# A change to a kernel

A Trainium2 kernel in Tile. Each change is traced through the code before it is run; then its result is given, and at the end why.

## The inputs

From the reference program:

~~~python
D_MODEL = 1024
BATCH = 1
SEQ = 512
DEPTH = 1
N_META = 16
CHUNK = 128
ROPE_BASE = 10000.0
EPS = 1e-6
MLA_HEADS = 8
MLA_Q_LORA = 384
MLA_KV_LORA = 256
MLA_NOPE = 64
MLA_ROPE = 32
MLA_V = 64
MLA_QK = MLA_NOPE + MLA_ROPE
RET_HEADS = 8
RET_DK = 64
RET_DV = 128
PEER_HEADS = 8
PEER_NKEYS = 128
PEER_EXPERTS = PEER_NKEYS * PEER_NKEYS
PEER_DQ = 128
PEER_TOPK = 16
PEER_BLOCK = 256
IN_SIZES = (MLA_Q_LORA, MLA_KV_LORA, MLA_ROPE, RET_HEADS * RET_DK, RET_HEADS * RET_DK,
            RET_HEADS * RET_DV, RET_HEADS * RET_DV, D_MODEL, D_MODEL)
IN_WIDTH = sum(IN_SIZES)
POOL_WINDOWS = (2, 4, 8, 16)
POOL_GROUPS = len(POOL_WINDOWS)
POOL_WIDTH = D_MODEL // 2
POOL_GW = POOL_WIDTH // POOL_GROUPS
N_HEADS = 16
HEAD_DIM = 64
N_KV_GROUPS = 2
HPG = N_HEADS // N_KV_GROUPS
NSA_WIDTH = N_HEADS * HEAD_DIM
KV_WIDTH = N_KV_GROUPS * HEAD_DIM
CMP_LEN = 32
CMP_STRIDE = 16
CMP_HIDDEN = 256
SEL_BLOCK = 64
N_SEL = 16
WINDOW = 512
Q_BLOCK = 64
SEL_BONUS = 1e4
NEG_INF = -1e30
def setup_inputs(seed=0):
    out = dict(first_inputs(seed))
    for name, value in second_inputs(seed + 1).items():
        if name != "x":
            out[name + "_2"] = value
    return out
def setup_inputs(seed=0):
    import zlib
    import numpy as np
    out = dict(_drawn_inputs(seed))
    spreads = {}
    factors = {'g_q_lora': 7.112,
     'g_kv_lora': 6.195,
     'g_qk_q': 7.521,
     'g_qk_k': 6.839,
     'g_ret_gn': 24.659,
     'pe_k_2': 57.013,
     'pe_v_2': 36.078,
     'g_ffn': 7.332,
     'norm_mix_2': 7.263,
     'pool_scale_2': 4.249,
     'w_ck1_2': 5.246,
     'w_ck2_2': 5.031,
     'norm_mlp_2': 3.056}
    for name, (base, spread) in spreads.items():
        noise = np.random.default_rng([zlib.crc32(name.encode()), seed]).standard_normal(out[name].shape)
        drawn = base * np.exp(spread * noise) if base else spread * noise
        out[name] = __import__('jax').numpy.asarray(drawn.astype(out[name].dtype))
    for name, factor in factors.items():
        out[name] = (out[name] * factor).astype(out[name].dtype)
    return out
~~~

## The kernel

This version passes the check below. Parts that the changes do not touch are left out, as marked.

~~~python
import math
from contextlib import ExitStack
import numpy as np
import concourse.bass as bass
import concourse.tile as tile
from concourse import mybir
F32 = mybir.dt.float32
F32R = mybir.dt.float32r
U32 = mybir.dt.uint32
I32 = mybir.dt.int32
AF = mybir.ActivationFunctionType
OP = mybir.AluOpType
AX = mybir.AxisListType
P = 128
T = 512
M = 16
L = T + M
NT = T // P
D = 1024
KD = D // P
EPS = 1e-6
NEG = -1e30
GT = 3
TD = 3 * P
TB = 16
NTB = TD // TB
SLOT = 8 * L
def _chunks(w, width):
    k, n = w.shape
    a = w.reshape(k // P, P, n // width, width).transpose(2, 1, 0, 3)
    return np.ascontiguousarray(a).reshape(n // width, P, (k // P) * width)
def _cols(v):
    return np.ascontiguousarray(np.asarray(v).reshape(-1, P).T)
def _rope_tab(pos, half, base=10000.0):
    inv = (np.float32(base) ** (-np.arange(half, dtype=np.float32) / np.float32(half))).astype(np.float32)
    ang = pos.astype(np.float32)[:, None] * inv[None, :]
    return np.cos(ang).astype(np.float32), np.sin(ang).astype(np.float32)
def _constants():
    f = np.float32
    ident = np.eye(P, dtype=f)
# ... lines 41 to 76 left out
C_ID, C_MASK, C_TRI, C_IOTA, C_INV, C_ONE, C_CMP = 0, 128, 640, 768, 896, 960, 964
R_MLA, R_NSA, R_CMP = 0, 320, 832
def _layout(i):
# ... lines 80 to 103 left out
    a["v_rows"] = np.ascontiguousarray(i["peer_v"][0])
    a["gcol"] = np.ascontiguousarray(np.concatenate([
        _cols(i["g_mix"][0]), _cols(i["g_q_lora"][0]), _cols(i["g_kv_lora"][0]), _cols(i["g_ffn"][0]),
        _cols(i["norm_mix_2"][0]), _cols(i["norm_mlp_2"][0]), _cols(i["norm_final_2"]),
# ... lines 108 to 117 left out
    a["w_pool"] = np.ascontiguousarray(i["w_pool_2"][0].transpose(1, 0, 2)).reshape(P, 512)
    pe = np.stack([i["pe_k_2"][0], i["pe_v_2"][0]], 0)
    pe = pe.transpose(2, 0, 1).reshape(64, 64)
    a["pe"] = np.ascontiguousarray(np.concatenate([pe, pe], 0))
# ... lines 122 to 132 left out
    a["w_f2"] = np.concatenate([_chunks(f2[b * 1024:(b + 1) * 1024], 256) for b in range(4)], 0)
    return a
G_MIX, G_QL, G_KVL, G_FFN, G_MIX2, G_MLP2, G_FIN, G_POOL = 0, 8, 11, 13, 21, 29, 37, 45
def build(tc, A, OUT, tap=None):
    nc = tc.nc
    es = ExitStack()
    V, S, G, TE = nc.vector, nc.scalar, nc.gpsimd, nc.tensor
    if tap is None:
        tap = lambda *a: None
    def pool(name, bufs=1, stack=es, **kw):
        return stack.enter_context(tc.tile_pool(name=name, bufs=bufs, **kw))
    cp = pool("cst")
    dp = pool("dram", space=bass.MemoryType.DRAM)
    banks = {}
    def psum(tag, n, stack):
        banks[tag] = (pool("psum" + tag, stack=stack, space=bass.MemoryType.PSUM, reuse_waits="tile"), n)
    def bank(tag, name):
        p, n = banks[tag]
        return p.tile([P, 512], F32, name=name, tag=tag, bufs=n)
    def mmps(name="mm"):
        return bank("mm", name)
    def tpps(name="tp"):
        return bank("tp", name)
    cst = cp.tile([P, 964 + NT * 64], F32, name="cstt")
    nc.sync.dma_start(cst, A["cst"])
    gcol = cp.tile([P, 49], F32, name="gcolt")
    nc.sync.dma_start(gcol, A["gcol"])
    rope = cp.tile([P, 960], F32, name="ropet")
    nc.sync.dma_start(rope, A["rope"])
    eps = cp.tile([P, 1], F32, name="epst")
    V.memset(eps, EPS)
    ident = cst[:, C_ID:C_ID + P]
    iota = cst[:, C_IOTA:C_IOTA + P]
    ones = cst[:, C_ONE:C_ONE + 1]
    flip = [0]
    def split(src, hi, lo, lo_eng=None):
        S.copy(hi, src)
        (lo_eng or V).tensor_tensor(lo, src, hi.bitcast(F32), op=OP.subtract)
    wts = {}
    def weight_pool(stack, words=2048, tag="w", bufs=2):
        wts[tag] = (pool("wts" + tag, stack=stack), words, bufs)
    def weights(ap, n, lo_pool=3, tag="w"):
        wp, words, bufs = wts[tag]
        raw = wp.tile([P, words], F32, name=tag + "r", bufs=bufs)
        nc.sync.dma_start(raw[:, :n], ap)
        hi = wp.tile([P, words], F32R, name=tag + "h", bufs=2)
        lo = wp.tile([P, words], F32R, name=tag + "l", bufs=2)
        flip[0] += 1
        if isinstance(lo_pool, int):
            lo_pool = V if flip[0] % lo_pool else G
        split(raw[:, :n], hi[:, :n], lo[:, :n], lo_pool)
        return hi, lo
    def kview(pair, kt, width):
        return tuple(t[:, :kt * width].rearrange("p (k c) -> p k c", k=kt) for t in pair)
    def mm3(out, l, r, first, last):
        (lh, ll), (rh, rl) = l, r
        TE.matmul(out, lh, rh, start=first, stop=False)
        TE.matmul(out, lh, rl, start=False, stop=False)
        TE.matmul(out, ll, rh, start=False, stop=last)
    def fm(out, w, act, c0, t0, n, kt=KD):
        for k in range(kt):
            mm3(out, (w[0][:, k, c0:c0 + P], w[1][:, k, c0:c0 + P]),
                (act[0][k][:, t0:t0 + n], act[1][k][:, t0:t0 + n]), k == 0, k == kt - 1)
    def tm(out, w, act, c0, n, t0, m, kt=KD):
        for k in range(kt):
            mm3(out, (act[0][k][:, t0:t0 + m], act[1][k][:, t0:t0 + m]),
                (w[0][:, k, c0:c0 + n], w[1][:, k, c0:c0 + n]), k == 0, k == kt - 1)
    def toks(n):
        return [(t, t * P, min(P, n - t * P)) for t in range((n + P - 1) // P)]
    def rstd_cols(sqs, n, width, out):
        ps = tpps(name="ssq")
        for t, t0, m in toks(n):
            for k, s in enumerate(sqs):
                TE.matmul(ps[:m, t:t + 1], s[:, t0:t0 + m], ones, start=k == 0, stop=k == len(sqs) - 1)
        for a, b, m in ((0, NT, P),) + (((NT, NT + 1, M),) if n > T else ()):
            S.activation(out[:m, a:b], ps[:m, a:b], AF.Sqrt, scale=1.0 / width, bias=eps[:m])
            V.reciprocal(out[:m, a:b], out[:m, a:b])
    def ks(t):
        return [t[:, k] for k in range(t.shape[1])]
    def norm_fm(src, n, g0, put, sq, xn, row):
        for k in range(KD):
            S.activation(sq[:, k, :n], src[:, k, :n], AF.Square)
        col = cp.tile([P, 8], F32, name="ncol", bufs=2)
        rstd_cols(ks(sq), n, D, col)
        ps = tpps(name="nb")
        for t, t0, m in toks(T):
            TE.matmul(ps[:, t0:t0 + m], col[:m, t:t + 1].to_broadcast([m, P]), ident, start=True, stop=True)
        S.copy(row[:, :T], ps)
        if n > T:
            ps = tpps(name="nb")
            TE.matmul(ps[:, :M], col[:M, NT:NT + 1].to_broadcast([M, P]), ident[:M, :M], start=True, stop=True)
            S.copy(row[:, T:n], ps[:, :M])
        for k in range(KD):
            V.scalar_tensor_tensor(xn[:, k, :n], src[:, k, :n], gcol[:, g0 + k:g0 + k + 1], row[:, :n],
                                   op0=OP.mult, op1=OP.mult)
            put(k, xn[:, k, :n])
    def put_split(hi, lo):
        def f(k, x):
            split(x, hi[k], lo[k], G if k % 3 == 2 else V)
        return f
    def rope_op(dst, src, c, sn, sp, shape, tp, add=None):
        m, h, w = shape
        hf = w // 2
        a = tp.tile([P, 256], F32, name="ropea", bufs=2)
        b = tp.tile([P, 256], F32, name="ropeb", bufs=2)
        a = a[:m, :h * w].rearrange("p (h d) -> p h d", h=h)
        b = b[:m, :h * w].rearrange("p (h d) -> p h d", h=h)
        if len(c) == 1:
            V.tensor_tensor(a, src, c[0], op=OP.mult)
        else:
            V.tensor_tensor(a[:, :, :hf], src[:, :, :hf], c[0], op=OP.mult)
            V.tensor_tensor(a[:, :, hf:], src[:, :, hf:], c[1], op=OP.mult)
        V.tensor_tensor(b[:, :, :hf], src[:, :, hf:], sn, op=OP.mult)
        V.tensor_tensor(b[:, :, hf:], src[:, :, :hf], sp, op=OP.mult)
        (add or G).tensor_tensor(dst, a, b, op=OP.add)
    def rope_tab(off, w, m, h):
        hf = w // 2
        c = rope[:m, off:off + w][:, None, :].to_broadcast([m, h, w])
        sn = rope[:m, off + w:off + w + hf][:, None, :].to_broadcast([m, h, hf])
        sp = rope[:m, off + w + hf:off + 2 * w][:, None, :].to_broadcast([m, h, hf])
        return (c,), sn, sp
    def big(pool_, name, dt=F32, words=SLOT):
        return pool_.tile([P, words], dt, name=name, tag="s")
    def two(tp, name="t2", dt=F32):
        return tp.tile([P, L], dt, name=name, tag="t2")
    h1 = cp.tile([P, KD, L], F32, name="h1")
    st = ExitStack()
    psum("mm", 6, st)
    psum("tp", 2, st)
    weight_pool(st)
    sp_ = pool("slots", bufs=6, stack=st)
    t2 = pool("mtwo", bufs=10, stack=st)
    tp = pool("mtmp", stack=st)
    tap("norm1")
    src = A["hT"].rearrange("p (k t) -> p k t", k=KD)
    for k in range(0, KD, 2):
        nc.sync.dma_start(h1[:, k:k + 2], src[:, k:k + 2])
    hn = tuple(ks(big(sp_, n, F32R).rearrange("p (k t) -> p k t", k=KD)) for n in ("hnh", "hnl"))
    gqk = tp.tile([P, 192], F32, name="gqkt")
    nc.sync.dma_start(gqk, A["gqk"].to_broadcast([P, 192]))
    norm_fm(h1, L, G_MIX, put_split(*hn), big(sp_, "sq").rearrange("p (k t) -> p k t", k=KD),
            big(sp_, "xn").rearrange("p (k t) -> p k t", k=KD), two(t2))
    tap("latent")
    def latent(t, wname, kt, g0, n, cols, pieces, rst):
        c = tuple(t[:, j * kt * n:(j + 1) * kt * n].rearrange("p (k t) -> p k t", k=kt) for j in range(2))
        sqs = []
        for k in range(kt):
            if k * P % cols == 0:
                w = kview(weights(A[wname][k * P // cols], KD * cols), KD, cols)
            s = two(t2)
            for a, b in pieces:
                ps = mmps()
                fm(ps[:, :b - a], w, hn, k * P % cols, a, b - a)
                g = gcol[:, g0 + k:g0 + k + 1]
                S.activation(c[0][:, k, a:b], ps[:, :b - a], AF.Copy, scale=g)
                V.scalar_tensor_tensor(c[1][:, k, a:b], ps[:, :b - a], g, c[0][:, k, a:b].bitcast(F32),
                                       op0=OP.mult, op1=OP.subtract)
                S.activation(s[:, a:b], ps[:, :b - a], AF.Square)
            sqs.append(s)
        rstd_cols(sqs, n, kt * P, rst)
        return tuple(map(ks, c))
    rq = tp.tile([P, 8], F32, name="rq")
    rkv = tp.tile([P, 8], F32, name="rkv")
    cq = latent(big(sp_, "cq", F32R), "w_cq", 3, G_QL, T, 128, ((0, T),), rq)
    ckv = latent(big(sp_, "ckv", F32R), "w_ckv", 2, G_KVL, L, 256, ((0, L // 2), (L // 2, L)), rkv)
    wk = two(t2)
    nc.sync.dma_start(wk[:, :KD * 32], A["w_kpe"][0])
    wkh, wkl = two(t2, "wkh", F32R), two(t2, "wkl", F32R)
    split(wk[:, :KD * 32], wkh[:, :KD * 32], wkl[:, :KD * 32])
    wkp = kview((wkh, wkl), KD, 32)
    kpe = tp.tile([P, 5, 32], F32, name="kpe")
    ssp = tp.tile([P, 8], F32, name="ssp")
    for t, t0, m in toks(L):
        ps = tpps(name="kpp")
        tm(ps[:m, :32], wkp, hn, 0, 32, t0, m)
        x = tp.tile([P, 2, 32], F32, name="kpx", bufs=2)
        S.activation(x[:m, 0], ps[:m, :32], AF.Square, accum_out=ssp[:m, t:t + 1])
        V.tensor_tensor(x[:m, 1], ps[:m, :32], gqk[:m, 160:192], op=OP.mult)
        rope_op(kpe[:m, t:t + 1], x[:m, 1:2], *rope_tab(R_MLA + 64 * t, 32, m, 1), (m, 1, 32), tp)
    tap("mlaq")
    qT = big(sp_, "qT").rearrange("p (h t) -> p h t", h=8)
    kT = big(sp_, "kT").rearrange("p (h t) -> p h t", h=8)
    ssq = tp.tile([P, NT, 8], F32, name="ssqq")
    for c in range(2):
        w = kview(weights(A["w_uq"][c], 3 * 384), 3, 384)
        for t, t0, m in toks(T):
# ... lines 319 to 321 left out
            s = two(t2)
            S.activation(s[:, :384], ps[:, :384], AF.Square)
            V.tensor_reduce(ssq[:, t, 4 * c:4 * c + 4], s[:, :384].rearrange("p (h d) -> p h d", h=4),
                            axis=AX.X, op=OP.add)
            q = two(t2)[:, :384].rearrange("p (h d) -> p h d", h=4)
            V.tensor_tensor(q[:, :, :64], pq[:, :, :64], gqk[:, None, :64].to_broadcast([P, 4, 64]), op=OP.mult)
            x = tp.tile([P, 4, 32], F32, name="qx", bufs=2)
# ... lines 329 to 334 left out
    sc = tp.tile([P, NT, 8], F32, name="scq")
    r2 = tp.tile([P, NT], F32, name="r2")
    V.tensor_tensor(r2, rq[:, :NT], rq[:, :NT], op=OP.mult)
    V.tensor_tensor(sc, ssq, r2[:, :, None].to_broadcast([P, NT, 8]), op=OP.mult)
    S.activation(sc, sc, AF.Sqrt, scale=1.0 / 96, bias=eps)
# ... lines 340 to 346 left out
    for t, t0, m in toks(L):
        for c in range(2):
# ... lines 349 to 357 left out
            rk = tp.tile([P, 4], F32, name="rk", bufs=2)[:m]
# ... lines 359 to 381 left out
    for i, t0, _ in toks(T):
        n = (i + 1) * P
        mx = tp.tile([P, 5, 8], F32, name="mx", bufs=2)
# ... lines 385 to 387 left out
        sm = tp.tile([P, 8, M], F32, name="sm", bufs=2)
# ... lines 389 to 416 left out
        pmt = tp.tile([P, P], F32, name="pmt", bufs=2)
        V.tensor_copy(pmt, pt[:, :P])
        TE.matmul(po, pmt, vm, start=False, stop=True, skip_group_check=True)
# ... lines 420 to 450 left out
        for t, t0, m in toks(L):
# ... lines 452 to 457 left out
    wst = tp.tile([P, 4, P], F32, name="wst")
    def state_add(k_, v_, m, first):
        for j in range(4):
            ps = tpps(name="kvp")
            TE.matmul(ps[:, :256], k_[:m, j * P:(j + 1) * P], v_(j)[:m], start=True, stop=True)
            for s in range(2):
                a, b = wst[s * 64:(s + 1) * 64, j], ps[s * 64:(s + 1) * 64, s * P:(s + 1) * P]
                if first:
                    V.tensor_copy(a, b)
                else:
                    V.tensor_tensor(a, b, a, op=OP.add)
    state_add(rkm, lambda j: rvm[j // 2][:, (j % 2) * 256:(j % 2 + 1) * 256], M, True)
    for t, t0, _ in toks(T):
# ... lines 471 to 478 left out
        for b in range(2):
            r = slice(b * 64, b * 64 + 64)
            ps = mmps()
            for j in range(4):
                TE.matmul(ps[:, j * P:(j + 1) * P], xT[1][r, j], xT[0][r, j], start=True, stop=True)
            sT = two(t2)[:, :512].rearrange("p (h c) -> p h c", h=4)
            V.tensor_tensor(sT, ps.rearrange("p (h c) -> p h c", h=4),
                            cst[:, None, C_TRI:C_TRI + P].to_broadcast([P, 4, P]), op=OP.mult)
            py = mmps()
            for j in range(4):
                o = py[:, j * P:(j + 1) * P]
                TE.matmul(o, sT[:, j], rv[:, t, (2 * j + b) * P:(2 * j + b + 1) * P], start=True, stop=False)
                TE.matmul(o, xT[0][r, j], wst[r, j], start=False, stop=True)
            st6 = tp.tile([P, 4, 6], F32, name="st6", bufs=2)
            mv = tp.tile([P, 4, 2], F32, name="mv", bufs=2)
# ... lines 494 to 496 left out
            rs = tp.tile([P, 4], F32, name="rs", bufs=2)
# ... lines 498 to 500 left out
            for j in range(4):
                V.tensor_scalar(y[:, t, (2 * j + b) * P:(2 * j + b + 1) * P], py[:, j * P:(j + 1) * P],
                                mv[:, j, 0:1], rs[:, j:j + 1], op0=OP.subtract, op1=OP.mult)
        if t + 1 < NT:
            state_add(rqk[1][:, t], lambda j: rv[:, t, j * 256:(j + 1) * 256], P, False)
    tap("retgate")
    for c in range(4):
        w = kview(weights(A["w_rg"][c], KD * 256), KD, 256)
        ggn = tp.tile([P, 256], F32, name="ggnt", bufs=2)
        nc.sync.dma_start(ggn, A["ggn"][:, c * 256:(c + 1) * 256].to_broadcast([P, 256]))
        for t, t0, m in toks(T):
            ps = mmps()
            tm(ps[:, :256], w, hn, 0, 256, t0, m)
            th = two(t2)[:, :256]
            S.activation(th, ps[:, :256], AF.Tanh, scale=0.5)
# ... lines 516 to 519 left out
    tap("y", y)
    yv_ = tuple(big(sp_, n, F32R)[:, :KD * T].rearrange("p (k t) -> p k t", k=KD) for n in ("yrh", "yrl"))
    yrT = tuple(map(ks, yv_))
    for t, t0, _ in toks(T):
        for c in range(2):
            pt = tpps()
            for j in range(4):
                TE.transpose(pt[:, j * P:(j + 1) * P], y[:, t, (4 * c + j) * P:(4 * c + j + 1) * P], ident)
            split(pt.rearrange("p (k t) -> p k t", k=4), yv_[0][:, 4 * c:4 * c + 4, t0:t0 + P],
                  yv_[1][:, 4 * c:4 * c + 4, t0:t0 + P])
    tap("merge1")
    def gated(wb, act, wg, act_g, kt):
        w = kview(weights(wg, KD * 256), KD, 256)
        th = []
        for j in range(2):
            ps = mmps()
            fm(ps, w, act_g, j * P, 0, T)
            x = two(t2)[:, :T]
            S.activation(x, ps, AF.Tanh, scale=0.5)
            th.append(x)
        w = kview(weights(wb, kt * 256), kt, 256)
        r = []
        for j in range(2):
            ps = mmps()
            fm(ps, w, act, j * P, 0, T, kt)
            V.scalar_tensor_tensor(th[j], th[j], 1.0, ps, op0=OP.add, op1=OP.mult)
            r.append(th[j])
        return r
    mg = (ks(big(sp_, "mgh", F32R)[:, :KD * T].rearrange("p (k t) -> p k t", k=KD)),
          [two(t2, "mgl", F32R)[:, :T] for _ in range(KD)])
    def merged(a, b, mg, d):
        G.tensor_tensor(a, a, b, op=OP.add)
        S.activation(mg[0][d], a, AF.Copy, scale=0.5)
        V.scalar_tensor_tensor(mg[1][d], a, 0.5, mg[0][d].bitcast(F32), op0=OP.mult, op1=OP.subtract)
    for c in range(4):
        a = gated(A["w_mla"][c], oT, A["w_za"][c], hn, 4)
        b = gated(A["w_ret"][c], yrT, A["w_zr"][c], hn, KD)
        for j in range(2):
            merged(a[j], b[j], mg, 2 * c + j)
    for c in range(4):
        w = kview(weights(A["w_mix"][c], KD * 256), KD, 256)
        for j in range(2):
            ps = mmps()
            fm(ps, w, mg, j * P, 0, T)
            hv = h1[:, 2 * c + j, :T]
            V.tensor_tensor(hv, ps, hv, op=OP.add)
    st.close()
    tap("h1", h1)
    tap("pnorm")
    st = ExitStack()
    psum("pu", 2, st)
    sts = ExitStack()
    psum("mm", 4, sts)
    psum("tp", 2, sts)
    tp = pool("ptmp", stack=st)
    weight_pool(st, 1024, "u")
    xs_ = tuple(tp.tile([P, KD, T], F32R, name=n) for n in ("xfh", "xfl"))
    xs = tuple(map(ks, xs_))
    xg = tp.tile([P, D], F32, name="xg")
    stn = ExitStack()
    tn = pool("ntmp", stack=stn)
    def put(k, x):
        split(x, xs[0][k], xs[1][k], G if k % 3 == 2 else V)
        pt = tpps()
        TE.transpose(pt[:, :P], x[:, GT * P:(GT + 1) * P], ident)
        S.copy(xg[:, k * P:(k + 1) * P], pt[:, :P])
    norm_fm(h1, T, G_FFN, put, tn.tile([P, KD, T], F32, name="sq"), tn.tile([P, KD, T], F32, name="xn"),
            tn.tile([P, T], F32, name="nrow"))
    stn.close()
    stn = ExitStack()
    tn = pool("ntmp2", stack=stn)
    tap("xfh", xs_[0]), tap("xfl", xs_[1])
    tap("pq")
    keys = tn.tile([P, P], F32, name="keyst")
    nc.sync.dma_start(keys, A["keys"])
    pq = tn.tile([P, 8, T], F32, name="pq")
    for j in range(8):
        w = kview(weights(A["w_pq"][j], KD * P, tag="u"), KD, P)
        ps = mmps()
        fm(ps, w, xs, 0, 0, T)
        S.copy(pq[:, j], ps)
    def top16(vals, idx, src, scratch):
        V.max(vals[:, 0:8], src)
        V.max_index(idx[:, 0:8], vals[:, 0:8], src)
        V.match_replace(scratch, vals[:, 0:8], src, -3e38)
        V.max(vals[:, 8:16], scratch)
        V.max_index(idx[:, 8:16], vals[:, 8:16], scratch)
    AHEAD = 32
    acts, done_u = {}, []
    def front(e):
        u = kview(weights(A["u_T"][e], D, G, "u"), KD, P)
        ps = bank("pu", "pu")
        fm(ps[:, :TD], u, xs, 0, 0, TD)
        acts[e] = tp.tile([P, TD], F32, name="act", bufs=AHEAD + 2)
        S.activation(acts[e], ps[:, :TD], AF.Gelu)
        done_u.append(e)
    tap("topk")
    ROWS = ((0, 1, 16), (1, 1, 8), (2, 1, 5), (3, 1, 4), (4, 1, 3), (5, 3, 2), (8, 8, 1))
    starts = [0, 16, 24, 29, 33, 36, 38, 40, 42]
    gd = dp.tile([NTB, P, P * TB], F32, name="gates")
    eg = tp.tile([P, 128], I32, name="eg")
    gg = tp.tile([P, 128], F32, name="gg")
    def topk(t, t0):
        val = tn.tile([P, 2, 8, 16], F32, name="tval", bufs=1)
        idx = tn.tile([P, 2, 8, 16], U32, name="tidx", bufs=1)
        for c in range(2):
            for b in range(2):
                ps = mmps()
                for h in range(4):
                    TE.matmul(ps[:, h * P:(h + 1) * P], pq[b * 64:b * 64 + 64, 4 * c + h, t0:t0 + P],
                              keys[b * 64:b * 64 + 64], start=True, stop=True)
                for h in range(4):
                    sc_ = tn.tile([P, P], F32, name="tscr", bufs=2)
                    top16(val[:, b, 4 * c + h], idx[:, b, 4 * c + h], ps[:, h * P:(h + 1) * P], sc_)
        cand = tn.tile([P, 8, 50], F32, name="cand", bufs=1)
# ... lines 635 to 640 left out
        sel = tn.tile([P, 8, 16], F32, name="sel", bufs=1)
        pos = tn.tile([P, 8, 16], U32, name="pos", bufs=1)
        for h in range(8):
            sc_ = tn.tile([P, P], F32, name="tscr", bufs=2)
            top16(sel[:, h], pos[:, h], cand[:, h], sc_[:, :50])
        gate = tn.tile([P, 8, 16], F32, name="gate", bufs=1)
        V.tensor_tensor(gate, sel, sel[:, :, 0:1].to_broadcast([P, 8, 16]), op=OP.subtract)
        S.activation(gate, gate, AF.Exp)
        gs = tn.tile([P, 8], F32, name="gs", bufs=1)
        V.tensor_reduce(gs, gate, axis=AX.X, op=OP.add)
        V.reciprocal(gs, gs)
        V.tensor_tensor(gate, gate, gs[:, :, None].to_broadcast([P, 8, 16]), op=OP.mult)
        pf = tn.tile([P, 128], F32, name="pf", bufs=1)
        V.tensor_copy(pf, pos.rearrange("p h j -> p (h j)"))
        af = tn.tile([P, 128], F32, name="af", bufs=1)
        bf = tn.tile([P, 128], F32, name="bf", bufs=1)
        V.tensor_scalar(af, pf, 42.0, 0.0, op0=OP.subtract, op1=OP.max)
        V.tensor_copy(bf, pf)
        for r in range(1, 9):
            x = tn.tile([P, 128], F32, name="rk1", bufs=2)
# ... lines 661 to 663 left out
        x = tn.tile([P, 128], F32, name="rk1", bufs=2)
        V.tensor_scalar(x, pf, 42.0, 0.0, op0=OP.subtract, op1=OP.max)
        V.tensor_tensor(bf, bf, x, op=OP.subtract)
        idf = tn.tile([P, 2, 128], F32, name="idf", bufs=1)
        V.tensor_copy(idf, idx.rearrange("p b h j -> p b (h j)"))
        ef = tn.tile([P, 2, 128], F32, name="ef", bufs=1)
        for b, rk_ in ((0, af), (1, bf)):
            iv = idf[:, b].rearrange("p (h r) -> p h r", h=8)
            for c in range(2):
                r_ = rk_[:, 64 * c:64 * c + 64, None]
                oh = tn.tile([P, 64, 16], F32, name="oh", bufs=1)
# ... lines 675 to 679 left out
                V.tensor_reduce(ef[:, b, 64 * c:64 * c + 64], oh, axis=AX.X, op=OP.add)
        if t == GT:
            V.scalar_tensor_tensor(ef[:, 0], ef[:, 0], float(P), ef[:, 1], op0=OP.mult, op1=OP.add)
            V.tensor_copy(eg, ef[:, 0])
            V.tensor_copy(gg, gate.rearrange("p h j -> p (h j)"))
            return
        pt = tpps()
        TE.transpose(pt[:, 0:P], ef[:, 0], ident)
        TE.transpose(pt[:, P:2 * P], ef[:, 1], ident)
        TE.transpose(pt[:, 2 * P:3 * P], gate.rearrange("p h j -> p (h j)"), ident)
        eT = tn.tile([P, 3, P], F32, name="eT", bufs=2)
        V.tensor_copy(eT, pt[:, :3 * P].rearrange("p (a t) -> p a t", a=3))
        for b0 in range(0, P, TB):
            stg = tn.tile([P, P, TB], F32, name="stg", bufs=2)
            for q0 in range(0, TB, 4):
                a1 = tn.tile([P, 2, 4, P], F32, name="oh12", bufs=2)
# ... lines 696 to 699 left out
                                eT[:, 2, b0 + q0:b0 + q0 + 4, None].to_broadcast([P, 4, P]), op=OP.mult)
                ps = mmps()
                for q in range(4):
                    TE.matmul(ps[:, q * P:(q + 1) * P], a1[:, 1, q], a1[:, 0, q], start=True, stop=True)
                S.copy(stg[:, :, q0:q0 + 4], ps.rearrange("p (q e) -> p e q", q=4))
            nc.sync.dma_start(gd[(t0 + b0) // TB], stg.rearrange("p e t -> p (e t)"))
    for t, t0, _ in toks(T):
        topk(t, t0)
    tap("eg", eg), tap("gg", gg)
    tap("ahead")
    while len(done_u) < AHEAD:
        front(len(done_u))
    stn.close()
    sts.close()
    tap("dense")
    tg = pool("gtmp", stack=st)
    weight_pool(st, 1024, "v")
    psum("py", 6, st)
    ag = tg.tile([P, 128], F32, name="ag")
    yg = tg.tile([P, D], F32, name="yg")
    py = [bank("py", f"py{j}") for j in range(6)]
    def gather(src, k):
        r = tg.tile([P, D], F32, name="row", bufs=4)
        G.indirect_dma_start(out=r, out_offset=None, in_=src,
                             in_offset=bass.IndirectOffsetOnAxis(ap=eg[:, k:k + 1], axis=0))
        return r
    def g_u(k):
        r = gather(A["u_rows"], k)
        V.scalar_tensor_tensor(r, r, 1.0, xg, op0=OP.mult, op1=OP.mult, accum_out=ag[:, k:k + 1])
        if k == 127:
            S.activation(ag, ag, AF.Gelu)
            V.tensor_tensor(ag, ag, gg, op=OP.mult)
    def g_v(k):
        r = gather(A["v_rows"], k)
        if k == 0:
            V.tensor_scalar(yg, r, ag[:, 0:1], None, op0=OP.mult)
        else:
            V.scalar_tensor_tensor(yg, r, ag[:, k:k + 1], yg, op0=OP.mult, op1=OP.add)
    NE = 4
    def back(e):
        if e % NE == 0:
            back.g = tg.tile([P, NTB, NE * TB], F32, name="gin", bufs=2)
            nc.sync.dma_start(back.g, gd[:, :, e * TB:(e + NE) * TB].rearrange("b p x -> p b x"))
        v = weights(A["v_rows"][e * P:(e + 1) * P], D, V, "v")
        a = acts.pop(e)
        av = a.rearrange("p (b t) -> p b t", b=NTB)
        V.tensor_tensor(av, av, back.g[:, :, (e % NE) * TB:(e % NE + 1) * TB], op=OP.mult)
        ah = tg.tile([P, TD], F32R, name="ah", bufs=2)
        al = tg.tile([P, TD], F32R, name="al", bufs=2)
# ... lines 749 to 753 left out
    with tc.manual_schedule(engines={mybir.EngineType.Pool}):
        for e in range(P):
            u1 = AHEAD + (e + 1) * (P - AHEAD) // P
            while len(done_u) < u1:
                front(len(done_u))
            back(e)
            for k in (2 * e, 2 * e + 1):
                g_u(k) if k < 128 else g_v(k - 128)
    tap("pback")
    for t in range(NT):
        for d in range(2):
            if t == GT:
                yv = yg[:, d * 512:(d + 1) * 512]
            else:
                yv = tp.tile([P, 512], F32, name="ysb", bufs=1)
                (S.copy if d else V.tensor_copy)(yv, py[2 * t + d])
            pt = bank("pu", "pt")
            for j in range(4):
                TE.transpose(pt[:, j * P:(j + 1) * P], yv[:, j * P:(j + 1) * P], ident)
            hv = h1[:, 4 * d:4 * d + 4, t * P:(t + 1) * P]
            V.tensor_tensor(hv, pt.rearrange("p (k t) -> p k t", k=4), hv, op=OP.add)
    st.close()
    tap("h2", h1)
    tap("n2")
    st = ExitStack()
    stp = ExitStack()
    psum("mm", 6, stp)
    psum("tp", 2, stp)
    weight_pool(st)
    sp_ = pool("slots2", bufs=7, stack=st)
    t2 = pool("atwo", bufs=6, stack=st)
    tp = pool("atmp", stack=st)
    def slot(name, dt=F32):
        return big(sp_, name, dt, KD * T).rearrange("p (k t) -> p k t", k=KD)
    hn = tuple(ks(slot(n, F32R)) for n in ("h2h", "h2l"))
    norm_fm(h1, T, G_MIX2, put_split(*hn), slot("sq"), slot("xn"), two(t2))
    tap("kv2")
    xc = []
    xs2 = slot("xc")
    kvs = big(sp_, "kvs", F32, KD * T)
    vcb = kvs[:, 3072:3584].rearrange("p (g a d) -> p g a d", g=2, a=4)
    w2 = kvs[:, 3584:3840]
    kcT = kvs[:, 3840:3904]
    w = kview(weights(A["w_kvc"][0], KD * 256), KD, 256)
    pe = tp.tile([P, 64], F32, name="pet")
    nc.sync.dma_start(pe, A["pe"])
    for x in range(2):
        ps = mmps()
        fm(ps, w, hn, x * P, 0, T)
        kc = two(t2)[:, :T]
        S.copy(kc, ps)
        xx = xs2.rearrange("p k t -> p (k t)")[:, x * D:(x + 1) * D].rearrange("p (l g n) -> p l g n", l=16, g=2)
        G.memset(xx, 0.0)
# ... lines 807 to 812 left out
        xc.append(xx)
    nc.sync.dma_start(w2, A["w_c2"])
    G.memset(vcb, 0.0)
    for x, wname in enumerate(("w_c1k", "w_c1v")):
        w1 = big(sp_, "wc1", F32, KD * T).rearrange("p (l c) -> p l c", l=16)
        nc.sync.dma_start(w1.rearrange("p l c -> p (l c)"), A[wname])
        hid = tp.tile([P, 2, 64], F32, name="hid", bufs=2)
        for m in range(2):
            ps = tpps()
            for l in range(16):
                TE.matmul(ps[:, :64], w1[:, l, m * P:(m + 1) * P], xc[x][:, l].rearrange("p g n -> p (g n)"),
                          start=l == 0, stop=l == 15)
            S.activation(hid[:, m], ps[:, :64], AF.Gelu_apprx_tanh)
        ps = tpps()
        for m in range(2):
            TE.matmul(ps[:64, :64], hid[:, m], w2[:, (2 * x + m) * 64:(2 * x + m + 1) * 64], start=m == 0, stop=m == 1)
        if x == 0:
            kd = tp.tile([64, 2, 64], F32, name="kd")
            rope_op(kd[:, 0:1], ps[:64, None, :64], *rope_tab(R_CMP, 64, 64, 1), (64, 1, 64), tp)
            V.tensor_copy(kd[:, 1], kd[:, 0])
            pt = tpps()
            TE.transpose(pt[:, :64], kd.rearrange("p a d -> p (a d)"), ident[:64, :64])
            V.tensor_copy(kcT, pt[:, :64])
        else:
            for g in range(2):
                for j in range(4):
                    V.tensor_copy(vcb[32 * j:32 * j + 32, g, j], ps[32 * g:32 * g + 32, :64])
    tap("kcT", kcT), tap("vcb", vcb)
    kT = kvs[:, :2048].rearrange("p (b g t) -> p b g t", b=2, g=2)
    vt = kvs[:, 2048:3072].rearrange("p (t b g d) -> p t b g d", t=NT, b=2, g=2)
    for br in range(2):
        w = kview(weights(A["w_kv"][br], KD * 256), KD, 256)
        for t, t0, m in toks(T):
# ... lines 846 to 848 left out
            kr = tp.tile([P, 2, 64], F32, name="kr", bufs=2)
# ... lines 850 to 861 left out
        for t, t0, m in toks(T):
# ... lines 863 to 871 left out
    gts = tp.tile([P, NT, 48], F32, name="gts")
    for t, t0, m in toks(T):
        ps = tpps()
        tm(ps[:, :48], wgp, hn, 0, 48, t0, m)
        S.activation(gts[:, t], ps[:, :48], AF.Tanh, scale=0.5)
    V.tensor_scalar(gts, gts, 1.0, 0.5, op0=OP.add, op1=OP.mult)
    gv = gts.rearrange("p t (h b) -> p t b h", b=3)
    tap("attn2")
    SC = 64.0 ** -0.5
    ysl = tuple(slot(n, F32R) for n in ("ynh", "ynl"))
    osl = slot("o2").rearrange("p k t -> p (k t)")
    for i, t0, _ in toks(T):
# ... lines 884 to 894 left out
        mc = tp.tile([P, 2, 16], F32, name="mc", bufs=2)
        V.tensor_reduce(mc[:, 0], cs, axis=AX.X, op=OP.max)
        V.tensor_tensor(cs, cs, mc[:, 0, :, None].to_broadcast([P, 16, 32]), op=OP.subtract)
        S.activation(cs, cs, AF.Exp, scale=SC)
# ... lines 899 to 915 left out
        for br in range(2):
            for g in range(2):
                po = mmps(name="po2")
                mx = tp.tile([P, 3, 8], F32, name="mx2", bufs=3)
                for h in range(8):
# ... lines 921 to 929 left out
                    S.activation(s[:, :n], s[:, :n], AF.Exp, scale=SC, bias=mx[:, 1, h:h + 1],
                                 accum_out=mx[:, 2, h:h + 1])
                    pt = tpps()
                    for j in range(i + 1):
                        TE.transpose(pt[:, j * P:(j + 1) * P], s[:, j * P:(j + 1) * P], ident)
                    pT = two(t2)
                    (V.tensor_copy if h % 3 == 2 else S.copy)(pT[:, :n], pt[:, :n])
                    for j in range(i + 1):
                        TE.matmul(po[:, h * 64:(h + 1) * 64], pT[:, j * P:(j + 1) * P], vt[:, j, br, g],
# ... lines 939 to 946 left out
        for c in range(2):
            pt = tpps()
            for j in range(4):
                TE.transpose(pt[:, j * P:(j + 1) * P], ov[:, (4 * c + j) * P:(4 * c + j + 1) * P], ident)
            split(pt.rearrange("p (k t) -> p k t", k=4), ysl[0][:, 4 * c:4 * c + 4, t0:t0 + P],
                  ysl[1][:, 4 * c:4 * c + 4, t0:t0 + P])
    tap("ynh", ysl[0]), tap("ynl", ysl[1])
    tap("pool2")
    wpl = two(t2)
    nc.sync.dma_start(wpl[:, :512], A["w_pool"])
    yps = slot("yps", F32R)
    yp = (ks(yps[:, :4]), ks(yps[:, 4:]))
    for c in range(2):
        w = kview(weights(A["w_u"][c], KD * 256), KD, 256)
        for j in range(2):
            g = 2 * c + j
            ps = mmps()
            fm(ps, w, hn, j * P, 0, T)
            u = two(t2)[:, :T]
            S.copy(u, ps)
            cur = u
            for e in range(g + 1):
# ... lines 969 to 977 left out
            ps = mmps()
            TE.matmul(ps, wpl[:, g * P:(g + 1) * P], d, start=True, stop=True)
            gg_ = gcol[:, G_POOL + g:G_POOL + g + 1]
            S.activation(yp[0][g], ps, AF.Copy, scale=gg_)
            V.scalar_tensor_tensor(yp[1][g], ps, gg_, yp[0][g].bitcast(F32), op0=OP.mult, op1=OP.subtract)
    tap("yps", yps)
    tap("merge2")
    mg = tuple(ks(slot(n, F32R)) for n in ("m2h", "m2l"))
    for c in range(4):
        a = gated(A["w_pp"][c], yp, A["w_gm"][c], hn, 4)
        b = gated(A["w_pn"][c], tuple(map(ks, ysl)), A["w_gm"][4 + c], hn, KD)
        for j in range(2):
            merged(a[j], b[j], mg, 2 * c + j)
    for c in range(4):
        w = kview(weights(A["w_out2"][c], KD * 256), KD, 256)
        for j in range(2):
            ps = mmps()
            fm(ps, w, mg, j * P, 0, T)
            V.tensor_tensor(h1[:, 2 * c + j, :T], ps, h1[:, 2 * c + j, :T], op=OP.add)
    st.close()
    tap("h3", h1)
    tap("ff")
    st = ExitStack()
    weight_pool(st)
    sp_ = pool("slots3", bufs=7, stack=st)
    t2 = pool("ftwo", bufs=5, stack=st)
    hn = tuple(ks(slot(n, F32R)) for n in ("h3h", "h3l"))
    norm_fm(h1, T, G_MLP2, put_split(*hn), slot("sq"), slot("xn"), two(t2))
    for b in range(4):
        f = tuple(ks(slot(n, F32R)) for n in ("fh", "fl"))
        for c in range(4):
            w = kview(weights(A["w_f1"][4 * b + c], KD * 256), KD, 256)
            for j in range(2):
                ps = mmps()
                fm(ps, w, hn, j * P, 0, T)
                r = two(t2)[:, :T]
                S.activation(r, ps, AF.Relu)
                V.tensor_tensor(r, r, r, op=OP.mult)
                split(r, f[0][2 * c + j], f[1][2 * c + j])
        for c in range(4):
            w = kview(weights(A["w_f2"][4 * b + c], KD * 256), KD, 256)
            for j in range(2):
                ps = mmps()
                fm(ps, w, f, j * P, 0, T)
                V.tensor_tensor(h1[:, 2 * c + j, :T], ps, h1[:, 2 * c + j, :T], op=OP.add)
    tap("fin")
    outv = OUT.rearrange("p (k t) -> p k t", k=KD)
    def put_out(k, x):
        nc.sync.dma_start(outv[:, k], x)
    norm_fm(h1, T, G_FIN, put_out, slot("sq"), slot("xn"), two(t2))
    st.close()
    stp.close()
    es.close()
def kernel(**inputs):
    import concourse.bacc as _bacc
    import concourse.tile as _tile
# ... lines 1034 to 1037 left out
    for name, a in _layout(inputs).items():
        arrays[f"in_{name}_dram"] = a
        aps[name] = nc.dram_tensor(f"in_{name}_dram", a.shape, _mybir.dt.from_np(a.dtype), kind="ExternalInput").ap()
    out = nc.dram_tensor("out_0_dram", (P, KD * T), F32, kind="ExternalOutput").ap()
# ... lines 1042 to 1044 left out
    got = r.results[0]["out_0_dram"]
    return np.ascontiguousarray(got.reshape(P, KD, T).transpose(2, 1, 0)).reshape(1, T, D)
~~~

## The check

Each version is built for the chip and then run in the instruction-level simulator with its race detector on. The run must end, and the outputs must be finite and agree with the reference within bounds. A version can fail by a data race, a semaphore race, a deadlock, NaN or inf, wrong values, a read of memory that it has not written, or a refusal by the build. The simulator fills memory that was never written with NaN and refuses most reads of bytes that still belong to an earlier tile. Tile gives a tile its slot at its first write; tiles of one tag take their slots in the order in which the code first writes them, while other ready work may be reordered; a deadlock over slots is found when the kernel is built. The race detector takes semaphore waits and drains, with what follows from them, as order. Queue order serves between TensorE's matmuls and transposes, except in the row-tile case below; on another engine it does not order a compute instruction's write after an earlier compute instruction's read, whatever the distance. It also counts as data races, when nothing orders them, two engines on one PSUM bank and 32-partition quadrant, reads included; two matmuls from different row tiles of one tiling mode into one bank and quadrant; and two Pool instructions in which different Q7 cores both read or both write the same 16 partitions, the cores being counted from each operand's start partition. A wait on an engine's compute instruction covers its earlier compute instructions. Most reads of SBUF or PSUM bytes last written under another tensor's name are refused, padding included.

## Change 1, to the kernel above

~~~diff
--- before.py
+++ after.py
@@ -140,12 +140,14 @@
     if tap is None:
         tap = lambda *a: None
     def pool(name, bufs=1, stack=es, **kw):
+        if kw.get("space") != bass.MemoryType.DRAM:
+            kw["reuse_waits"] = "tile"
         return stack.enter_context(tc.tile_pool(name=name, bufs=bufs, **kw))
     cp = pool("cst")
     dp = pool("dram", space=bass.MemoryType.DRAM)
     banks = {}
     def psum(tag, n, stack):
-        banks[tag] = (pool("psum" + tag, stack=stack, space=bass.MemoryType.PSUM, reuse_waits="tile"), n)
+        banks[tag] = (pool("psum" + tag, stack=stack, space=bass.MemoryType.PSUM), n)
     def bank(tag, name):
         p, n = banks[tag]
         return p.tile([P, 512], F32, name=name, tag=tag, bufs=n)
@@ -209,23 +211,36 @@
             V.reciprocal(out[:m, a:b], out[:m, a:b])
     def ks(t):
         return [t[:, k] for k in range(t.shape[1])]
-    def norm_fm(src, n, g0, put, sq, xn, row):
+    class Squares:
+        def __init__(self, tp, n):
+            self.tp, self.n, self.acc = tp, n, None
+        def add(self, x, eng=None):
+            q = two(self.tp, "sq")[:, :self.n]
+            S.activation(q, x, AF.Square)
+            if self.acc is None:
+                self.acc = q
+            else:
+                (eng or G).tensor_tensor(self.acc, self.acc, q, op=OP.add)
+        def row(self):
+            n = self.n
+            col = cp.tile([P, 8], F32, name="ncol", bufs=2)
+            rstd_cols([self.acc], n, D, col)
+            row = two(self.tp, "row")
+            ps = tpps(name="nb")
+            for t, t0, m in toks(T):
+                TE.matmul(ps[:, t0:t0 + m], col[:m, t:t + 1].to_broadcast([m, P]), ident, start=True, stop=True)
+            S.copy(row[:, :T], ps)
+            if n > T:
+                ps = tpps(name="nb")
+                TE.matmul(ps[:, :M], col[:M, NT:NT + 1].to_broadcast([M, P]), ident[:M, :M], start=True, stop=True)
+                S.copy(row[:, T:n], ps[:, :M])
+            return row[:, :n]
+    def norm_fm(src, sqs, g0, put):
+        row = sqs.row()
         for k in range(KD):
-            S.activation(sq[:, k, :n], src[:, k, :n], AF.Square)
-        col = cp.tile([P, 8], F32, name="ncol", bufs=2)
-        rstd_cols(ks(sq), n, D, col)
-        ps = tpps(name="nb")
-        for t, t0, m in toks(T):
-            TE.matmul(ps[:, t0:t0 + m], col[:m, t:t + 1].to_broadcast([m, P]), ident, start=True, stop=True)
-        S.copy(row[:, :T], ps)
-        if n > T:
-            ps = tpps(name="nb")
-            TE.matmul(ps[:, :M], col[:M, NT:NT + 1].to_broadcast([M, P]), ident[:M, :M], start=True, stop=True)
-            S.copy(row[:, T:n], ps[:, :M])
-        for k in range(KD):
-            V.scalar_tensor_tensor(xn[:, k, :n], src[:, k, :n], gcol[:, g0 + k:g0 + k + 1], row[:, :n],
-                                   op0=OP.mult, op1=OP.mult)
-            put(k, xn[:, k, :n])
+            xn = two(sqs.tp, "xn")[:, :sqs.n]
+            V.scalar_tensor_tensor(xn, src[k][:, :sqs.n], gcol[:, g0 + k:g0 + k + 1], row, op0=OP.mult, op1=OP.mult)
+            put(k, xn)
     def put_split(hi, lo):
         def f(k, x):
             split(x, hi[k], lo[k], G if k % 3 == 2 else V)
@@ -255,23 +270,30 @@
         return pool_.tile([P, words], dt, name=name, tag="s")
     def two(tp, name="t2", dt=F32):
         return tp.tile([P, L], dt, name=name, tag="t2")
-    h1 = cp.tile([P, KD, L], F32, name="h1")
+    xp = pool("xhalf")
+    def halves(name, tag, dt=F32):
+        h = [xp.tile([P, 4, L], dt, name=name, tag=tag, bufs=2) for _ in range(2)]
+        return h, [h[k // 4][:, k % 4] for k in range(KD)]
+    hd = dp.tile([KD, P, T], F32, name="hd")
     st = ExitStack()
     psum("mm", 6, st)
     psum("tp", 2, st)
     weight_pool(st)
-    sp_ = pool("slots", bufs=6, stack=st)
-    t2 = pool("mtwo", bufs=10, stack=st)
-    tp = pool("mtmp", stack=st)
+    sp_ = pool("slots", bufs=5, stack=st)
+    t2 = pool("mtwo", bufs=9, stack=st)
+    stm = ExitStack()
+    tp = pool("mtmp", stack=stm)
     tap("norm1")
     src = A["hT"].rearrange("p (k t) -> p k t", k=KD)
-    for k in range(0, KD, 2):
-        nc.sync.dma_start(h1[:, k:k + 2], src[:, k:k + 2])
-    hn = tuple(ks(big(sp_, n, F32R).rearrange("p (k t) -> p k t", k=KD)) for n in ("hnh", "hnl"))
+    _, h1 = halves("h1", "xa")
+    sqs = Squares(t2, L)
+    for k in range(KD):
+        nc.sync.dma_start(h1[k], src[:, k])
+        sqs.add(h1[k], V if k % 2 else G)
+    hn = (ks(big(sp_, "hnh", F32R).rearrange("p (k t) -> p k t", k=KD)), halves("hnl", "xb", F32R)[1])
     gqk = tp.tile([P, 192], F32, name="gqkt")
     nc.sync.dma_start(gqk, A["gqk"].to_broadcast([P, 192]))
-    norm_fm(h1, L, G_MIX, put_split(*hn), big(sp_, "sq").rearrange("p (k t) -> p k t", k=KD),
-            big(sp_, "xn").rearrange("p (k t) -> p k t", k=KD), two(t2))
+    norm_fm(h1, sqs, G_MIX, put_split(*hn))
     tap("latent")
     def latent(t, wname, kt, g0, n, cols, pieces, rst):
         c = tuple(t[:, j * kt * n:(j + 1) * kt * n].rearrange("p (k t) -> p k t", k=kt) for j in range(2))
@@ -528,6 +550,9 @@
             split(pt.rearrange("p (k t) -> p k t", k=4), yv_[0][:, 4 * c:4 * c + 4, t0:t0 + P],
                   yv_[1][:, 4 * c:4 * c + 4, t0:t0 + P])
     tap("merge1")
+    stm.close()
+    qst = ExitStack()
+    qp = pool("ntwo", bufs=7, stack=qst, side="right")
     def gated(wb, act, wg, act_g, kt):
         w = kview(weights(wg, KD * 256), KD, 256)
         th = []
@@ -556,15 +581,17 @@
         b = gated(A["w_ret"][c], yrT, A["w_zr"][c], hn, KD)
         for j in range(2):
             merged(a[j], b[j], mg, 2 * c + j)
+    sqs = Squares(qp, T)
     for c in range(4):
         w = kview(weights(A["w_mix"][c], KD * 256), KD, 256)
         for j in range(2):
             ps = mmps()
             fm(ps, w, mg, j * P, 0, T)
-            hv = h1[:, 2 * c + j, :T]
-            V.tensor_tensor(hv, ps, hv, op=OP.add)
+            k = 2 * c + j
+            V.tensor_tensor(h1[k][:, :T], ps, h1[k][:, :T], op=OP.add)
+            sqs.add(h1[k][:, :T], V if k == KD - 1 else G)
+            nc.sync.dma_start(hd[k], h1[k][:, :T])
     st.close()
-    tap("h1", h1)
     tap("pnorm")
     st = ExitStack()
     psum("pu", 2, st)
@@ -573,22 +600,17 @@
     psum("tp", 2, sts)
     tp = pool("ptmp", stack=st)
     weight_pool(st, 1024, "u")
-    xs_ = tuple(tp.tile([P, KD, T], F32R, name=n) for n in ("xfh", "xfl"))
-    xs = tuple(map(ks, xs_))
     xg = tp.tile([P, D], F32, name="xg")
-    stn = ExitStack()
-    tn = pool("ntmp", stack=stn)
+    xs = tuple([x[:, :T] for x in halves("xf", tag, F32R)[1]] for tag in ("xb", "xa"))
     def put(k, x):
         split(x, xs[0][k], xs[1][k], G if k % 3 == 2 else V)
         pt = tpps()
         TE.transpose(pt[:, :P], x[:, GT * P:(GT + 1) * P], ident)
         S.copy(xg[:, k * P:(k + 1) * P], pt[:, :P])
-    norm_fm(h1, T, G_FFN, put, tn.tile([P, KD, T], F32, name="sq"), tn.tile([P, KD, T], F32, name="xn"),
-            tn.tile([P, T], F32, name="nrow"))
-    stn.close()
+    norm_fm(h1, sqs, G_FFN, put)
+    qst.close()
     stn = ExitStack()
     tn = pool("ntmp2", stack=stn)
-    tap("xfh", xs_[0]), tap("xfl", xs_[1])
     tap("pq")
     keys = tn.tile([P, P], F32, name="keyst")
     nc.sync.dma_start(keys, A["keys"])
@@ -604,7 +626,7 @@
         V.match_replace(scratch, vals[:, 0:8], src, -3e38)
         V.max(vals[:, 8:16], scratch)
         V.max_index(idx[:, 8:16], vals[:, 8:16], scratch)
-    AHEAD = 32
+    AHEAD = 46
     acts, done_u = {}, []
     def front(e):
         u = kview(weights(A["u_T"][e], D, G, "u"), KD, P)
@@ -703,8 +725,8 @@
                     TE.matmul(ps[:, q * P:(q + 1) * P], a1[:, 1, q], a1[:, 0, q], start=True, stop=True)
                 S.copy(stg[:, :, q0:q0 + 4], ps.rearrange("p (q e) -> p e q", q=4))
             nc.sync.dma_start(gd[(t0 + b0) // TB], stg.rearrange("p e t -> p (e t)"))
-    for t, t0, _ in toks(T):
-        topk(t, t0)
+    for t in (GT, 0, 1, 2):
+        topk(t, t * P)
     tap("eg", eg), tap("gg", gg)
     tap("ahead")
     while len(done_u) < AHEAD:
@@ -760,6 +782,9 @@
             for k in (2 * e, 2 * e + 1):
                 g_u(k) if k < 128 else g_v(k - 128)
     tap("pback")
+    hh, h1 = halves("h2", "xb")
+    for k in range(KD):
+        nc.sync.dma_start(h1[k][:, :T], hd[k])
     for t in range(NT):
         for d in range(2):
             if t == GT:
@@ -770,23 +795,29 @@
             pt = bank("pu", "pt")
             for j in range(4):
                 TE.transpose(pt[:, j * P:(j + 1) * P], yv[:, j * P:(j + 1) * P], ident)
-            hv = h1[:, 4 * d:4 * d + 4, t * P:(t + 1) * P]
+            hv = hh[d][:, :, t * P:(t + 1) * P]
             V.tensor_tensor(hv, pt.rearrange("p (k t) -> p k t", k=4), hv, op=OP.add)
     st.close()
-    tap("h2", h1)
+    qst = ExitStack()
+    qp = pool("ntwo", bufs=4, stack=qst, side="right")
+    sqs = Squares(qp, T)
+    for k in range(KD):
+        sqs.add(h1[k][:, :T], V if k % 2 else G)
     tap("n2")
     st = ExitStack()
     stp = ExitStack()
     psum("mm", 6, stp)
     psum("tp", 2, stp)
     weight_pool(st)
-    sp_ = pool("slots2", bufs=7, stack=st)
+    sp_ = pool("slots2", bufs=6, stack=st)
     t2 = pool("atwo", bufs=6, stack=st)
-    tp = pool("atmp", stack=st)
+    stm = ExitStack()
     def slot(name, dt=F32):
         return big(sp_, name, dt, KD * T).rearrange("p (k t) -> p k t", k=KD)
-    hn = tuple(ks(slot(n, F32R)) for n in ("h2h", "h2l"))
-    norm_fm(h1, T, G_MIX2, put_split(*hn), slot("sq"), slot("xn"), two(t2))
+    hn = (ks(slot("h2h", F32R)), [x[:, :T] for x in halves("h2l", "xa", F32R)[1]])
+    norm_fm(h1, sqs, G_MIX2, put_split(*hn))
+    qst.close()
+    tp = pool("atmp", stack=stm)
     tap("kv2")
     xc = []
     xs2 = slot("xc")
@@ -982,27 +1013,33 @@
             V.scalar_tensor_tensor(yp[1][g], ps, gg_, yp[0][g].bitcast(F32), op0=OP.mult, op1=OP.subtract)
     tap("yps", yps)
     tap("merge2")
+    stm.close()
+    qst = ExitStack()
+    qp = pool("ntwo", bufs=4, stack=qst, side="right")
     mg = tuple(ks(slot(n, F32R)) for n in ("m2h", "m2l"))
     for c in range(4):
         a = gated(A["w_pp"][c], yp, A["w_gm"][c], hn, 4)
         b = gated(A["w_pn"][c], tuple(map(ks, ysl)), A["w_gm"][4 + c], hn, KD)
         for j in range(2):
             merged(a[j], b[j], mg, 2 * c + j)
+    sqs = Squares(qp, T)
     for c in range(4):
         w = kview(weights(A["w_out2"][c], KD * 256), KD, 256)
         for j in range(2):
             ps = mmps()
             fm(ps, w, mg, j * P, 0, T)
-            V.tensor_tensor(h1[:, 2 * c + j, :T], ps, h1[:, 2 * c + j, :T], op=OP.add)
+            k = 2 * c + j
+            V.tensor_tensor(h1[k][:, :T], ps, h1[k][:, :T], op=OP.add)
+            sqs.add(h1[k][:, :T], V if k == KD - 1 else G)
     st.close()
-    tap("h3", h1)
     tap("ff")
     st = ExitStack()
     weight_pool(st)
-    sp_ = pool("slots3", bufs=7, stack=st)
+    sp_ = pool("slots3", bufs=5, stack=st)
     t2 = pool("ftwo", bufs=5, stack=st)
-    hn = tuple(ks(slot(n, F32R)) for n in ("h3h", "h3l"))
-    norm_fm(h1, T, G_MLP2, put_split(*hn), slot("sq"), slot("xn"), two(t2))
+    hn = (ks(slot("h3h", F32R)), [x[:, :T] for x in halves("h3l", "xa", F32R)[1]])
+    norm_fm(h1, sqs, G_MLP2, put_split(*hn))
+    sqs = Squares(qp, T)
     for b in range(4):
         f = tuple(ks(slot(n, F32R)) for n in ("fh", "fl"))
         for c in range(4):
@@ -1019,12 +1056,16 @@
             for j in range(2):
                 ps = mmps()
                 fm(ps, w, f, j * P, 0, T)
-                V.tensor_tensor(h1[:, 2 * c + j, :T], ps, h1[:, 2 * c + j, :T], op=OP.add)
+                k = 2 * c + j
+                V.tensor_tensor(h1[k][:, :T], ps, h1[k][:, :T], op=OP.add)
+                if b == 3:
+                    sqs.add(h1[k][:, :T], V if k == KD - 1 else G)
     tap("fin")
     outv = OUT.rearrange("p (k t) -> p k t", k=KD)
     def put_out(k, x):
         nc.sync.dma_start(outv[:, k], x)
-    norm_fm(h1, T, G_FIN, put_out, slot("sq"), slot("xn"), two(t2))
+    norm_fm(h1, sqs, G_FIN, put_out)
+    qst.close()
     st.close()
     stp.close()
     es.close()
~~~

### Trace

**1. The hunks.**
- `pool` adds `reuse_waits="tile"` to every non-DRAM pool; `psum` drops its own copy.
- `Squares` and a new `norm_fm`: squares summed on G/V, one matmul per token tile, `xn` in tag `t2`.
- `xp`: tags `xa` and `xb`, 2 bufs each, [P,4,L]. New DRAM tile `hd`. `slots` 6→5, `mtwo` 10→9, `mtmp` on `stm`.
- merge1: `stm` closes, right-side `qp` (7) opens, squares and `hd` stores follow.
- pnorm: `xs` in `xb`/`xa`. `AHEAD` 46. `topk` order 3,0,1,2.
- pback: `h1` reloaded from `hd` into `xb`. Then `qp` (4), `slots2` 6, `slots3` 5, `atmp` on `stm`.
- merge2 and ff: squares follow the residual adds, final norm from `qp`.

**2. Pool keywords.** PSUM pools still receive `reuse_waits="tile"`, now from `pool`. `dp` passes DRAM and receives nothing. Left-side closes are LIFO: `mtmp` is the last opened printed pool when `stm` closes, and so is `atmp`. `qp` is on the other side, so closing `st` under it crosses nothing.

**3. First norm.** k=0 makes q0 the accumulator. k=1 adds on V, k=2 on G, k=7 on V; all are fp32 SBUF operands, legal on both engines. `h1[k]` is [128,528], loaded in full. `rstd_cols([acc])` runs each column with start and stop both true. `row` is written over 0:512 and 512:528 before `row[:, :n]` is read. Dividing by D is unchanged, so the value differs only in fp32 summation order.

**4. Does `slots`=5 hold the same work?** Earlier, `hnh` and `hnl` took 2 of 6, leaving 4. Now `hnh` takes 1 of 5, leaving 4. At merge1, `hnh`, `oT`, `yrh`, `yrl`, `mgh` make 5. In `slots2`, 7−2 and 6−1 both leave 5. `slots3` holds `h3h` and two f pairs: 5. The counts agree.

**5. Does `mtwo`=9 deadlock in merge1?** Eight `mgl` tiles end up live, and each c adds a0,a1,b0,b1. For c=0 that is 4 tiles; for c=2 it is 4+4=8. At c=3: mg0..5 (6), a0, a1, b0 fill 9, and b1's tanh finds no slot. What frees one? `G.tensor_tensor(a, a, b)` for j=0 is the last use of b0. It needs b0's product with `ps`, hence the `w_ret` weights and `fm` for j=0. The weight tag has two buffers and `mm` six banks (b1's gate bank stays occupied); neither needs b1's t2 slot. That work is ready and may pass the blocked tanh. b0 goes, b1 enters: 9 again. mg6 is next and reads a0, so a0 cannot supply the slot. But the j=1 merge add consumes b1 without touching mg6. b1 goes, mg6 enters, a0 goes, mg7 enters. First-write order a0,a1,b0,b1,mg6,mg7 is kept. No cycle.

**6. Does writing `xfl` over `h1` lock up?** `xs[1][0]` needs `h1` half 0 in `xa`, which is still read by `V.scalar_tensor_tensor` for k=1,2,3. Those need only `qp` slots: row plus xn0..xn3 is 5 of 7, with the accumulator released after its matmuls. After k=3 and the half's `hd` stores, half 0 is free and lo 0..3 run, freeing xn0..3. xn4..7 then read half 1, and lo 4..7 follow. xn4 and xn5 can enter early (7 slots full) without blocking lo 0. With fewer than 5 slots this would stick; 7 suffices. `xfh` takes `xb`, whose `hnl` was last read in merge1.

**7. Residual round trip.** `hd[k]` is stored after the add into `h1[k][:, :T]`, for k=0..7, [128,512] each. At pback each is loaded into `xb` once the last `front` has read `xfh`. Two DMAs on one queue give no order, as the Trainium skill says of DMAs; a completion wait is required. `hd` is a Tile tile, so store-to-load is a tracked dependency with its semaphore. `hh[d][:, :, t*P:...]` stops at 512, inside what was loaded. The later squares also stop at T.

**8. `AHEAD`=46.** There are 48 `act` slots. At e=0, u1=46+82//128=46, live 46. At e=1, u1=47 with one popped: 46. At e=63, u1=87, live 24. At e=127, u1=128. The bound holds. Pool's fixed order puts each lo subtraction before that trip's gathers; its u buffers are freed by PE, whose `pu` bank is freed by Gelu into a free act slot. No wait returns to a later gather.

**9. `topk` order.** t=3 fills `eg` and `gg` and returns; 0,1,2 write `gd` blocks 0..23. Neither output is overwritten by the others.

**10. Space, in bytes per partition.** `cst` pool: 4896+224+3840+32+64=9056; with `xp` 33792, base 42848. The limit is about 224−16 KiB = 212992. A yardstick: the old first section used 25952+49152+101376+21120=197600 plus at least 14272 of printed `mtmp` tiles, 211872, and built.
- merge1: 42848+49152+84480+19008+14784=210272.
- topk: base + `ptmp` (73728+4096+2048) + 24576 = 147296, plus about 59488 = 206784.
- dense: 147296 + 39424 + 24576 = 211296.
- n2 with `qp`: 42848+49152+98304+12672+8448=211424.
- attn2 without `qp`: 202976 + `atmp`, 512 more than before. Printed `atmp` tiles are 8224, giving 211200.

All are below 212992, and those formed in full are below the yardstick. Left-out lines may add tiles to `atmp` and `tg`; that part stays unproved.

**11. Second and third norms.** `h2l` in `xa` replaces `xfl`, dead after the fronts; `h1` is in `xb`, so nothing aliases. `qp`=4 covers row and three `xn`. `h3l` waits for `h2l`, last read in merge2. In ff, squares start only at b==3 after the final add, and `add` for k=0 sets the new accumulator. The output DMA reads a tracked `xn`. `tp` has no printed use after either `stm.close()` before it is rebound.

**12. Weighing.** The riskiest new access is `xfl` written into `h1`'s slots; the 7 buffers of `qp` and the hold on `h1` until its last reader close it. Next comes the 9-slot `mtwo`, closed by the early release of b0 and b1. The remaining doubt is the tight space in attn2 and dense, plus tile-level reuse across pools, whose rule the Trainium skill does not say. No fault was found; a pass is forecast.

Verdict before the run: it passes the check (chance of passing: 79 in 100).

### Result

The version passed the check.

## Why change 1 passed

A near version deadlocked:

~~~text
DeadlockException: Deadlock detected!
Tile xf_5098 (needed by I-5118, InstTensorTensor from kernel.py::172) is waiting for a slot of tag 'xa' of pool 'xhalf' (bufs=2); all of that tag's slots are held by h1_90, h1_91.
Tile xn_5136 (needed by I-5137, InstTensorScalarPtr from kernel.py::242) is waiting for a slot of tag 't2' of pool 'ntwo' (bufs=4); all of that tag's slots are held by row_5108, xn_5115, xn_5122, xn_5129.
Tile uh_5244 (needed by I-5246, InstTensorCopy from kernel.py::171) is waiting for a slot of tag 'uh' (without tag= or offset=, a tile's tag is its name) of pool 'wtsu' (bufs=2); all of that tag's slots are held by uh_5180, uh_5212.
[cut]
~~~

From that version to this one:

~~~diff
--- before.py
+++ after.py
@@ -553,5 +553,5 @@
     stm.close()
     qst = ExitStack()
-    qp = pool("ntwo", bufs=4, stack=qst, side="right")
+    qp = pool("ntwo", bufs=7, stack=qst, side="right")
     def gated(wb, act, wg, act_g, kt):
         w = kview(weights(wg, KD * 256), KD, 256)
~~~

The riskiest place is the norm before PEER. `xs` puts the low parts in tag `xa`, whose two slots hold the two `h1` halves. The first low tile takes half 0's slot, so it must wait until `V.scalar_tensor_tensor(xn, src[k][:, :sqs.n], ...)` has read half 0 for k=0..3 and the `hd[k]` stores of that half are done. Until then no low part is written, and each `xn` must live on because `split` still reads it.

The pool therefore has to hold `row` and four `xn` tiles, five `t2` slots. `qp = pool("ntwo", bufs=7, stack=qst, side="right")` gives that and two spare. After k=3, half 0 is released, low parts 0 to 3 are written, and their `xn` slots come back for k=4 to 7.

The near version has `bufs=4`. Its message shows the cycle: `xf_5098` waits for `xa`, held by `h1_90` and `h1_91`, while `xn_5136`, the fourth `xn`, waits for `ntwo`, held by `row_5108` and three `xn`. The `uh_5244` line is likely a consequence. The deciding rule, a slot freed only after its tile's last reader, comes from the code and this message. The near version yields no program, so nothing reaches a chip.

The trace in hindsight. The forecast was right. Step 6 decided it: it counted `row` plus xn0..xn3 as 5 of 7 and said "With fewer than 5 slots this would stick", which the near run with 4 bears out. Step 10 has one error: its `ptmp` sum of 73728+4096+2048 counts `act`, `xg` and `ysb` but leaves out `eg` and `gg`, 512 bytes each. With them topk is 207808 and dense 212320, so dense stays under 212992 but is above the yardstick of 211872, and the claim that the totals formed in full are below the yardstick does not hold for it. The other byte totals of step 10 recount correctly with 32-byte padding, and the counts of step 8 (48 slots, 46, 47, 87, 128) hold. Steps 4, 8 and 10 leaned partly on left-out lines: the `oT` allocation, the rest of `back`, and unseen tiles of `atmp` and `tg`. The pass settles that space fits, that the nine `mtwo` slots of step 5 do not lock, and that reuse across pools passes the checker. It does not settle the chip, which is not run.

To carry over. When a change writes a result into the slots of the tile it is computed from, count how many intermediates must stay live until the source tile's last read, and compare that count with the intermediate pool's `bufs`.
